# A change to a kernel

A Trainium2 kernel in Tile for eight cores. Each change is traced through the code before it is run; then its result is given, and at the end why.

## The inputs

From the reference program:

~~~python
D_MODEL = 1024
BATCH = 1
SEQ = 512
DEPTH = 1
HEAD_DIM = 64
MOBA_HEADS = 8
NSA_HEADS = 8
NSA_GROUPS = 2
NSA_HPG = NSA_HEADS // NSA_GROUPS
N_HEADS_TOTAL = MOBA_HEADS + NSA_HEADS
MOBA_WIDTH = MOBA_HEADS * HEAD_DIM
NSA_WIDTH = NSA_HEADS * HEAD_DIM
NSA_KV_WIDTH = NSA_GROUPS * HEAD_DIM
MOBA_BLOCK = 256
MOBA_TOPK = 3
CMP_LEN = 32
CMP_STRIDE = 16
CMP_HIDDEN = 256
SEL_BLOCK = 64
SEL_TOPN = 16
WINDOW = 512
NUM_BUCKETS = 32
MAX_DISTANCE = 1024
Q_CHUNK = 64
EPS = 1e-6
NEG = -1e30
BIG = 1e30
SPLIT_SIZES = (MOBA_WIDTH, MOBA_WIDTH, MOBA_WIDTH, MOBA_WIDTH, NSA_WIDTH, NSA_KV_WIDTH, NSA_KV_WIDTH, NSA_KV_WIDTH, NSA_KV_WIDTH, NSA_KV_WIDTH, NSA_KV_WIDTH, 3 * NSA_HEADS, NSA_WIDTH, 2 * D_MODEL)
IN_WIDTH = sum(SPLIT_SIZES)
kernel_name = 'hybrid_moba_nsa_gated_block'
_drawn_inputs = setup_float32
def setup_float32(seed: int = 0) -> dict:
    key = jax.random.key(0)
    ks = jax.random.split(key, 19)
    def normal(k, shape, s):
        return jax.random.normal(k, shape, jnp.float32) * s
    def gain(k, shape):
        return 1.0 + 0.1 * jax.random.normal(k, shape, jnp.float32)
    L = DEPTH
    flat = CMP_LEN * HEAD_DIM
    return {
        'x': normal(ks[0], (BATCH, SEQ, D_MODEL), 1.0),
        'norm_w': gain(ks[1], (L, D_MODEL)),
        'w_in': normal(ks[2], (L, D_MODEL, IN_WIDTH), D_MODEL ** -0.5),
        'q_norm_a': gain(ks[3], (L, HEAD_DIM)),
        'k_norm_a': gain(ks[4], (L, HEAD_DIM)),
        'q_norm_b': gain(ks[5], (L, HEAD_DIM)),
        'k_norm_cmp': gain(ks[6], (L, HEAD_DIM)),
        'k_norm_sel': gain(ks[7], (L, HEAD_DIM)),
        'k_norm_win': gain(ks[8], (L, HEAD_DIM)),
        'cmp_pos_k': normal(ks[9], (L, CMP_LEN, HEAD_DIM), 0.1),
        'cmp_w1_k': normal(ks[10], (L, flat, CMP_HIDDEN), flat ** -0.5),
        'cmp_w2_k': normal(ks[11], (L, CMP_HIDDEN, HEAD_DIM), CMP_HIDDEN ** -0.5),
        'cmp_pos_v': normal(ks[12], (L, CMP_LEN, HEAD_DIM), 0.1),
        'cmp_w1_v': normal(ks[13], (L, flat, CMP_HIDDEN), flat ** -0.5),
        'cmp_w2_v': normal(ks[14], (L, CMP_HIDDEN, HEAD_DIM), CMP_HIDDEN ** -0.5),
        'rel_bias': normal(ks[15], (NUM_BUCKETS, N_HEADS_TOTAL), 0.5),
        'w_branch_a': normal(ks[16], (L, MOBA_WIDTH, D_MODEL), MOBA_WIDTH ** -0.5),
        'w_branch_b': normal(ks[17], (L, NSA_WIDTH, D_MODEL), NSA_WIDTH ** -0.5),
        'w_out': normal(ks[18], (L, D_MODEL, D_MODEL), D_MODEL ** -0.5),
    }
def setup_float32(seed=0):
    import zlib
    import numpy as np
    out = dict(_drawn_inputs(seed))
    spreads = {}
    factors = {'norm_w': 3.103,
     'q_norm_a': 8.0,
     'k_norm_a': 8.0,
     'q_norm_b': 8.0,
     'k_norm_cmp': 8.0,
     'k_norm_sel': 8.0,
     'k_norm_win': 8.0,
     'cmp_pos_k': 8.0,
     'cmp_pos_v': 7.002}
    for name, (base, spread) in spreads.items():
        noise = np.random.default_rng([zlib.crc32(name.encode()), seed]).standard_normal(out[name].shape)
        drawn = base * np.exp(spread * noise) if base else spread * noise
        out[name] = jnp.asarray(drawn.astype(out[name].dtype))
    for name, factor in factors.items():
        out[name] = (out[name] * factor).astype(out[name].dtype)
    return out
def setup_inputs():
    return {k: jnp.asarray(v).astype(jnp.bfloat16) for k, v in setup_float32(0).items()}
~~~

## The kernel

This version passes the check below. Lines that stand in the diff are not repeated here, as marked.

~~~python
import math
import numpy as np
import concourse.bass as bass
from concourse import mybir
from concourse.masks import make_identity
BF = mybir.dt.bfloat16
F16 = mybir.dt.float16
F32 = mybir.dt.float32
ALU = mybir.AluOpType
ACTF = mybir.ActivationFunctionType
AX = mybir.AxisListType
GROUPS = [list(range(8))]
EPS = 1e-6
NEG = -1e30
def input_shard_spec():
    return {}
def _bucket(dist):
    nf = np.maximum(dist, 16).astype(np.float32)
    large = 16 + (np.log(nf / np.float32(16)) / np.float32(math.log(64)) * np.float32(16)).astype(np.int32)
    return np.where(dist < 16, dist, np.minimum(large, 31))
def _bf16(a):
    import ml_dtypes
    return np.ascontiguousarray(a.astype(ml_dtypes.bfloat16))
# ... lines 24 to 43 stand in the diff
        tc.sbuf_pool(name="wts", bufs=1) as wp,
        tc.sbuf_pool(name="act", bufs=1) as ap_,
        tc.sbuf_pool(name="work", bufs=3) as wk,
        tc.psum_pool(name="mm", bufs=4) as pm,
# ... lines 48 to 142 stand in the diff
            S.activation(out=sqj[:], in_=xt[:, i], func=ACTF.Square, accum_out=ss[:])
            rs = wk.tile([128, 1], F32, name="rs")
            rsqrt_mean(rs[:], ss[:], 1, 1.0 / 1024, "rst")
            xn = wk.tile([128, 1024], F16, name="xn")
            V.tensor_scalar(xn[:], xt[:, i], rs[:], None, ALU.mult)
# ... lines 148 to 303 stand in the diff
                    T.transpose(pps[:, j], pr[:, 128 * j : 128 * j + 128], idb[:])
# ... lines 305 to 342 stand in the diff
        pc = wk.tile([128, 4, 31], BF, name="pc")
# ... lines 344 to 350 stand in the diff
            T.transpose(pcps[0:31, i], pc[:, i], idb[:])
        pcT = wk.tile([32, 4, 128], BF, name="pcT")
        V.tensor_copy(pcT[0:31], pcps[0:31])
        for i in range(4):
            T.matmul(oc_ps[:, i], lhsT=pcT[0:31, i], rhs=vcmp[0:31], start=True, stop=True)
# ... lines 356 to 386 stand in the diff
                T.matmul(
                    fps[64 * h : 64 * h + 64],
                    lhsT=mT[:, r],
                    rhs=wout[:, r, 512 * h : 512 * h + 512],
                    start=r == 0,
                    stop=r == 7,
                )
        res = ap_.tile([128, 512], BF, name="res")
        V.tensor_tensor(out=res[:], in0=fps[:], in1=xs[:], op=ALU.add)
        fin = ap_.tile([128, 8, 512], BF, name="fin")
        with tc.collective(replica_groups=GROUPS, shared_outs=[fin[:]], sems=1) as cc:
            (recv,) = cc.sems
            inc = cc.remote_dma_broadcast_einops(fin[:], res[:], remote_sem=recv, repeat="R p f -> S p R f")
            cc.wait_inc(recv, inc, acquire=[fin[:]])
        for h in range(2):
            nc.sync.dma_start(
                out=out[0].rearrange("(r t) (h c) -> h t r c", t=64, h=2)[h], in_=fin[64 * h : 64 * h + 64]
            )
~~~

## The check

Each version is built for the chip and then run in the instruction-level simulator with its race detector on. The run must end, and the outputs must be finite and agree with the reference within bounds. A version can fail by a data race, a semaphore race, a deadlock, NaN or inf, wrong values, a read of memory that it has not written, or a refusal by the build. The simulator fills memory that was never written with NaN and refuses most reads of bytes that still belong to an earlier tile. Tile gives a tile its slot at its first write; tiles of one tag take their slots in the order in which the code first writes them, while other ready work may be reordered; a deadlock over slots is found when the kernel is built. The race detector takes semaphore waits and drains, with what follows from them, as order. Queue order serves between TensorE's matmuls and transposes, except in the row-tile case below; on another engine it does not order a compute instruction's write after an earlier compute instruction's read, whatever the distance. It also counts as data races, when nothing orders them, two engines on one PSUM bank and 32-partition quadrant, reads included; two matmuls from different row tiles of one tiling mode into one bank and quadrant; and two Pool instructions in which different Q7 cores both read or both write the same 16 partitions, the cores being counted from each operand's start partition. A wait on an engine's compute instruction covers its earlier compute instructions. Most reads of SBUF or PSUM bytes last written under another tensor's name are refused, padding included.

## Change 1, to the kernel above

~~~diff
--- before.py
+++ after.py
@@ -24,20 +24,21 @@
 def kernel(tc, ins, outs):
     nc = tc.nc
     out = outs[0]
-    pid = nc.sync.partition_id()
-    grp = pid // 4
+    V, S, P, T = nc.vector, nc.scalar, nc.gpsimd, nc.tensor
     x = ins["x"]
     w_in = ins["w_in"]
+    pid = nc.sync.partition_id()
+    pid_p = nc.gpsimd.partition_id()
+    pid_v = nc.vector.partition_id()
     onehot = np.zeros((32, 512), np.float32)
-    dist = 511 - np.arange(512)
-    onehot[_bucket(dist), np.arange(512)] = 1.0
+    onehot[_bucket(511 - np.arange(512)), np.arange(512)] = 1.0
     onehot_d = nc.inline_tensor(_bf16(onehot), name="onehot")
-    flip_d = nc.inline_tensor(_bf16(np.eye(128, dtype=np.float32)[::-1]), name="flip")
     t = np.arange(512)
-    cm = np.where((np.arange(31) * 16 + 31)[None] <= t[:, None], 0.0, NEG).astype(np.float32)
-    cmask_d = nc.inline_tensor(np.ascontiguousarray(cm.reshape(4, 128, 31).transpose(1, 0, 2)), name="cmask")
-    rowv = (t >= 31).astype(np.float32).reshape(4, 128).T
-    rowv_d = nc.inline_tensor(np.ascontiguousarray(rowv), name="rowvalid")
+    cst = np.zeros((128, 128), np.float32)
+    cmn = np.where((np.arange(31) * 16 + 31)[None] <= t[:, None], 0.0, NEG).astype(np.float32)
+    cst[:, 0:124] = cmn.reshape(4, 128, 31).transpose(1, 0, 2).reshape(128, 124)
+    cst[:, 124:128] = (t >= 31).astype(np.float32).reshape(4, 128).T
+    cst_d = nc.inline_tensor(cst, name="cst")
     bias_dram = nc.dram_tensor("bias_scratch", [2, 640], BF)
     with (
         tc.sbuf_pool(name="const", bufs=1) as cp,
@@ -48,95 +49,88 @@
         tc.psum_pool(name="tp", bufs=2) as pt,
         tc.psum_pool(name="pv", bufs=2) as pv,
     ):
-        V, S, P, T = nc.vector, nc.scalar, nc.gpsimd, nc.tensor
         xt = ap_.tile([128, 4, 1024], BF, name="xt")
         xr = x[0].rearrange("(k p) c -> p k c", p=128)
-        nw = cp.tile([128, 8], BF, name="nw")
-        w1s = wp.tile([128, 8, 5, 64], BF, name="w1s")
-        wkv = wp.tile([128, 8, 6, 64], BF, name="wkv")
-        wzg = wp.tile([128, 8, 67], BF, name="wzg")
-        wgm = wp.tile([128, 8, 2, 128], BF, name="wgm")
         wi = w_in[0].rearrange("(k p) c -> p k c", p=128)
-        nc.sync.dma_start(out=xt[:, 0], in_=xr[:, 0])
-        nc.sync.dma_start(out=nw[:], in_=ins["norm_w"][0].rearrange("(k p) -> p k", p=128))
-        for s, c0 in enumerate((0, 512, 1024, 1536, 2048)):
-            nc.sync.dma_start(out=w1s[:, :, s], in_=wi[:, :, bass.ds(pid * 64 + c0, 64)])
-        for k in range(1, 4):
-            nc.sync.dma_start(out=xt[:, k], in_=xr[:, k])
-        for s in range(6):
-            nc.sync.dma_start(out=wkv[:, :, s], in_=wi[:, :, bass.ds(grp * 64 + (2560 + 128 * s), 64)])
-        nc.sync.dma_start(out=wzg[:, :, 0:64], in_=wi[:, :, bass.ds(pid * 64 + 3352, 64)])
-        nc.sync.dma_start(out=wzg[:, :, 64:67], in_=wi[:, :, bass.ds(pid * 3 + 3328, 3)])
-        for a in range(2):
-            nc.sync.dma_start(out=wgm[:, :, a], in_=wi[:, :, bass.ds(pid * 128 + (3864 + 1024 * a), 128)])
-        gains = cp.tile([128, 6], BF, name="gains")
-        for h in range(2):
-            for j, nme in enumerate(("q_norm_a", "k_norm_a", "q_norm_b", "k_norm_sel", "k_norm_win", "k_norm_cmp")):
-                S.dma_start(out=gains[64 * h : 64 * h + 64, j : j + 1], in_=ins[nme][0, :, None])
+        wkv = wp.tile([128, 8, 128], BF, name="wkv")
+        wown = wp.tile([128, 8, 387], BF, name="wown")
+        wgm = wp.tile([128, 8, 256], BF, name="wgm")
+        for k in range(4):
+            S.dma_start(out=xt[:, k], in_=xr[:, k])
+        nc.sync.dma_start(out=wkv[:], in_=wi[:, :, bass.ds(pid * 128 + 2560, 128)])
+        for s, c0 in enumerate((0, 2048, 512, 1024, 1536, 3352)):
+            nc.sync.dma_start(out=wown[:, :, 64 * s : 64 * s + 64], in_=wi[:, :, bass.ds(pid * 64 + c0, 64)])
+        nc.sync.dma_start(out=wown[:, :, 384:387], in_=wi[:, :, bass.ds(pid * 3 + 3328, 3)])
+        par = cp.tile([24, 128], BF, name="par")
+        P.dma_start(out=par[0:8], in_=ins["norm_w"][0].rearrange("(k p) -> k p", p=128))
+        for j, nme in enumerate(("q_norm_a", "k_norm_a", "q_norm_b", "k_norm_sel", "k_norm_win", "k_norm_cmp")):
+            P.dma_start(
+                out=par[8 + j : 9 + j, :].rearrange("o (h d) -> o h d", h=2),
+                in_=ins[nme][:, None, :].broadcast_to([1, 2, 64]),
+            )
         relb = cp.tile([32, 2], BF, name="relb")
         rb = ins["rel_bias"].rearrange("b (s h) -> b s h", s=2)
-        nc.sync.dma_start(out=relb[:], in_=rb[:, :, bass.ds(pid, 1)].rearrange("b s h -> b (s h)"))
+        P.dma_start(out=relb[:], in_=rb[:, :, bass.ds(pid_p, 1)].rearrange("b s h -> b (s h)"))
         oh = cp.tile([32, 512], BF, name="oh")
-        S.dma_start(out=oh[:], in_=onehot_d[:, :])
-        cmask = cp.tile([128, 4, 31], F32, name="cmask")
-        S.dma_start(out=cmask[:], in_=cmask_d[:, :, :])
-        rowvt = cp.tile([128, 4], F32, name="rowvt")
-        S.dma_start(out=rowvt[:], in_=rowv_d[:, :])
-        post = cp.tile([32, 128], BF, name="post")
-        S.dma_start(out=post[:, 0:64], in_=ins["cmp_pos_k"][0])
-        S.dma_start(out=post[:, 64:128], in_=ins["cmp_pos_v"][0])
-        w1c = wp.tile([128, 32, 256], BF, name="w1c")
-        nc.sync.dma_start(out=w1c[0:64], in_=ins["cmp_w1_k"][0].rearrange("(l d) h -> d l h", d=64))
-        nc.sync.dma_start(out=w1c[64:128], in_=ins["cmp_w1_v"][0].rearrange("(l d) h -> d l h", d=64))
+        P.dma_start(out=oh[:], in_=onehot_d[:, :])
+        cstt = cp.tile([128, 128], F32, name="cstt")
+        P.dma_start(out=cstt[:], in_=cst_d[:, :])
+        lj_p = pid_p % 4
+        for b, nme in enumerate(("cmp_pos_k", "cmp_pos_v")):
+            P.dma_start(out=par[16:24, 64 * b : 64 * b + 64], in_=ins[nme][0, bass.ds(lj_p * 8, 8), :])
+        cmask = cstt[:, 0:124].rearrange("p (a b) -> p a b", a=4)
+        rowvt = cstt[:, 124:128]
+        nc.sync.dma_start(out=wgm[:], in_=wi[:, :, bass.ds(pid * 256 + 3864, 256)])
+        w1c = wp.tile([128, 8, 256], BF, name="w1c")
         w2c = wp.tile([128, 2, 2, 64], BF, name="w2c")
+        lj = pid % 4
+        for b, nme in enumerate(("cmp_w1_k", "cmp_w1_v")):
+            nc.sync.dma_start(
+                out=w1c[64 * b : 64 * b + 64],
+                in_=ins[nme][0, bass.ds(lj * 512, 512), :].rearrange("(l d) h -> d l h", d=64),
+            )
         nc.sync.dma_start(out=w2c[:, 0], in_=ins["cmp_w2_k"][0].rearrange("(a p) d -> p a d", p=128))
         nc.sync.dma_start(out=w2c[:, 1], in_=ins["cmp_w2_v"][0].rearrange("(a p) d -> p a d", p=128))
-        wab = wp.tile([128, 8, 1024], BF, name="wab")
-        nc.sync.dma_start(out=wab[0:64], in_=ins["w_branch_a"][0].rearrange("(r d) n -> d r n", d=64))
-        nc.sync.dma_start(out=wab[64:128], in_=ins["w_branch_b"][0].rearrange("(r d) n -> d r n", d=64))
-        wout = wp.tile([128, 8, 1024], BF, name="wout")
-        nc.sync.dma_start(out=wout[:], in_=ins["w_out"][0].rearrange("(r p) n -> p r n", p=128))
-        xs = wp.tile([128, 512], BF, name="xs")
-        for h in range(2):
-            nc.sync.dma_start(out=xs[64 * h : 64 * h + 64, :], in_=x[0, bass.ds(pid * 64, 64), 512 * h : 512 * h + 512])
         idf = cp.tile([128, 128], F16, name="idf")
         make_identity(nc, idf[:])
         idb = cp.tile([128, 128], BF, name="idb")
         V.tensor_copy(idb[:], idf[:])
         flip = cp.tile([128, 128], BF, name="flip")
-        S.dma_start(out=flip[:], in_=flip_d[:, :])
+        P.memset(flip[:], 0.0)
+        P.affine_select(
+            out=flip[:], in_=flip[:], compare_op=ALU.not_equal, fill=1.0, base=-127, pattern=[[1, 128]], channel_multiplier=1
+        )
         mhalf = cp.tile([128, 8], F32, name="mhalf")
         V.memset(mhalf[:], -0.5)
-        g32 = cp.tile([128, 6], F32, name="g32")
-        V.tensor_copy(g32[:], gains[:])
-        V.tensor_scalar(g32[:, 0:1], g32[:, 0:1], 0.125, None, ALU.mult)
-        V.tensor_scalar(g32[:, 2:3], g32[:, 2:3], 0.125, None, ALU.mult)
-        nw32 = cp.tile([128, 8], F32, name="nw32")
-        V.tensor_copy(nw32[:], nw[:])
+        parps = pt.tile([128, 24], BF, name="tp")
+        T.transpose(parps[:], par[:], idb[0:24, 0:24])
+        part = cp.tile([128, 24], F32, name="part")
+        V.tensor_copy(part[:], parps[:])
+        nw32 = part[:, 0:8]
+        posT = part[:, 16:24]
+        gk = cp.tile([128, 4], F32, name="gk")
+        for j, (q, k) in enumerate(((8, 9), (10, 11), (10, 12), (10, 13))):
+            V.scalar_tensor_tensor(gk[:, j : j + 1], part[:, q : q + 1], 0.125, part[:, k : k + 1], ALU.mult, ALU.mult)
         bps = pm.tile([2, 512], F32, name="mm")
         T.matmul(bps[:], lhsT=relb[:], rhs=oh[:], start=True, stop=True)
         bsb = cp.tile([2, 640], BF, name="bsb")
         V.memset(bsb[:, 512:640], NEG)
         V.tensor_copy(bsb[:, 0:512], bps[:])
-        nc.sync.dma_start(out=bias_dram[:, :], in_=bsb[:])
+        P.dma_start(out=bias_dram[:, :], in_=bsb[:])
         ub = cp.tile([128, 2, 512], BF, name="ub")
         ubr = cp.tile([128, 2, 512], BF, name="ubr")
         for h in range(2):
-            src = bass.AP(bias_dram, 640 * h, [[1, 128], [1, 512]])
-            nc.sync.dma_start(out=ubr[:, h], in_=src)
+            P.dma_start(out=ubr[:, h], in_=bass.AP(bias_dram, 640 * h, [[1, 128], [1, 512]]))
             ups = pm.tile([128, 512], F32, name="mm")
             T.matmul(ups[:], lhsT=flip[:], rhs=ubr[:, h], start=True, stop=True)
             V.tensor_copy(ub[:, h], ups[:])
-        posps = pt.tile([128, 128], BF, name="tp")
-        T.transpose(posps[:, 0:32], post[:], idb[0:32, 0:32])
-        posT = cp.tile([128, 32], BF, name="posT")
-        V.tensor_copy(posT[:], posps[:, 0:32])
         def rsqrt_mean(dst, ss, n, scale, tmp_name):
             tmp = wk.tile([128, 8], F32, name=tmp_name)
             p = ss.shape[0]
             V.tensor_scalar(tmp[0:p, 0:n], ss, scale, EPS, ALU.mult, ALU.add)
             P.tensor_tensor(out=dst, in0=tmp[0:p, 0:n], in1=mhalf[0:p, 0:n], op=ALU.pow)
         hT = ap_.tile([128, 8, 512], F16, name="hT")
+        kvps = pv.tile([128, 4, 2, 64], F32, name="pv")
         for i in range(4):
             sqj = wk.tile([128, 1024], BF, name="sqj")
             ss = wk.tile([128, 1], F32, name="ss")
@@ -148,156 +142,88 @@
             hps = pt.tile([128, 8, 128], F16, name="tp")
             for k in range(8):
                 T.transpose(hps[:, k], xn[:, 128 * k : 128 * k + 128], idf[:])
+            tok = slice(128 * i, 128 * i + 128)
+            for k in range(5, 8):
+                S.activation(out=hT[:, k, tok], in_=hps[:, k], func=ACTF.Copy, scale=nw32[:, k : k + 1])
             V.tensor_tensor(
-                out=hT[:, :, 128 * i : 128 * i + 128],
-                in0=hps[:],
-                in1=nw32[:, :, None].broadcast_to([128, 8, 128]),
-                op=ALU.mult,
-            )
-        vall = ap_.tile([128, 4, 3, 64], BF, name="vall")
+                out=hT[:, 0:5, tok], in0=hps[:, 0:5], in1=nw32[:, 0:5, None].broadcast_to([128, 5, 128]), op=ALU.mult
+            )
+            for k in range(8):
+                T.matmul(kvps[:, i], lhsT=hT[:, k, tok], rhs=wkv[:, k], start=k == 0, stop=k == 7)
+        kvs = ap_.tile([128, 2, 4, 256], F16, name="kvs")
+        V.tensor_copy(
+            kvs[:, :, 0].rearrange("p g (t d) -> p g t d", t=4), kvps[:].rearrange("p t g d -> p g t d")
+        )
+        V.tensor_copy(kvs[:, :, 1:4], kvs[:, :, 0:1].broadcast_to([128, 2, 3, 256]))
+        kvr = ap_.tile([128, 8, 4, 64], F16, name="kvr")
+        with tc.collective(replica_groups=GROUPS, shared_outs=[kvr[:]], sems=1) as cc:
+            (recv,) = cc.sems
+            inc = cc.remote_dma_broadcast_einops(
+                kvr[:].rearrange("p r t d -> p r (t d)"),
+                kvs[:].rearrange("p g s f -> p (g s) f"),
+                remote_sem=recv,
+                rearrange="R p S f -> S p R f",
+            )
+            cc.wait_inc(recv, inc, acquire=[kvr[:]])
+        wab = wp.tile([128, 8, 1024], BF, name="wab")
+        nc.sync.dma_start(out=wab[0:64], in_=ins["w_branch_a"][0].rearrange("(r d) n -> d r n", d=64))
+        nc.sync.dma_start(out=wab[64:128], in_=ins["w_branch_b"][0].rearrange("(r d) n -> d r n", d=64))
+        wout = wp.tile([128, 8, 1024], BF, name="wout")
+        nc.sync.dma_start(out=wout[:], in_=ins["w_out"][0].rearrange("(r p) n -> p r n", p=128))
+        xs = wp.tile([128, 512], BF, name="xs")
+        for h in range(2):
+            nc.sync.dma_start(out=xs[64 * h : 64 * h + 64, :], in_=x[0, bass.ds(pid * 64, 64), 512 * h : 512 * h + 512])
+        vall = ap_.tile([128, 4, 64], BF, name="vall")
         zs = ap_.tile([128, 4, 2, 64], F32, name="zs")
         tg = ap_.tile([128, 4, 3], F32, name="tg")
-        lowT = ap_.tile([64, 4, 512], F16, name="lowT")
-        upT = ap_.tile([128, 2, 512], F16, name="upT")
-        for i in range(4):
-            g1 = pm.tile([128, 8, 64], F32, name="mm")
-            g2 = pm.tile([128, 256], F32, name="mm")
+        qT = ap_.tile([128, 512], F16, name="qT")
+        kaT = ap_.tile([64, 512], F16, name="kaT")
+        qkn = ap_.tile([128, 4, 3, 64], F16, name="qkn")
+        for i in range(4):
+            tok = slice(128 * i, 128 * i + 128)
+            g1 = pm.tile([128, 512], F32, name="mm")
             for k in range(8):
-                lh = hT[:, k, 128 * i : 128 * i + 128]
-                st, sp = k == 0, k == 7
-                T.matmul(g1[:, 0:5], lhsT=lh, rhs=w1s[:, k], start=st, stop=sp)
-            for k in range(8):
-                lh = hT[:, k, 128 * i : 128 * i + 128]
-                st, sp = k == 0, k == 7
-                T.matmul(g2[:, 0:256], lhsT=lh, rhs=wkv[:, k, 2:6], start=st, stop=sp)
-            g3 = pm.tile([128, 128], F32, name="mm")
-            for k in range(8):
-                lh = hT[:, k, 128 * i : 128 * i + 128]
-                st, sp = k == 0, k == 7
-                T.matmul(g3[:, 0:67], lhsT=lh, rhs=wzg[:, k], start=st, stop=sp)
-            raw = wk.tile([128, 5, 64], F32, name="raw")
-            V.tensor_copy(raw[:, 0:2], g1[:, 0:2])
-            V.tensor_copy(raw[:, 2], g1[:, 4])
-            V.tensor_copy(raw[:, 3], g2[:, 0:64])
-            V.tensor_copy(raw[:, 4], g2[:, 128:192])
-            sq = wk.tile([128, 5, 64], F32, name="sq")
-            S.activation(out=sq[:], in_=raw[:], func=ACTF.Square)
-            s5 = wk.tile([128, 5], F32, name="s5")
-            V.tensor_reduce(s5[:], sq[:], AX.X, ALU.add)
-            r5 = wk.tile([128, 5], F32, name="r5")
-            rsqrt_mean(r5[:], s5[:], 5, 1.0 / 64, "rst")
-            qn = wk.tile([128, 8, 64], F16, name="qn")
-            V.tensor_tensor(
-                out=qn[:, 0:5], in0=raw[:], in1=r5[:, :, None].broadcast_to([128, 5, 64]), op=ALU.mult
-            )
-            V.tensor_copy(qn[:, 5], qn[:, 2])
-            V.tensor_copy(qn[:, 6], qn[:, 3])
-            tps = pt.tile([128, 6, 128], F16, name="tp")
-            tok = slice(128 * i, 128 * i + 128)
-            for j, src in enumerate((0, 1, 2, 4)):
-                T.transpose(tps[0:64, j], qn[:, src], idf[:])
-            T.transpose(tps[:, 4], qn[:, 4:6], idf[:])
-            T.transpose(tps[:, 5], qn[:, 5:7], idf[:])
-            for j, gi in enumerate((0, 1, 2, 4)):
-                V.tensor_scalar(lowT[:, j, tok], tps[0:64, j], g32[0:64, gi : gi + 1], None, ALU.mult)
-            for j, gi in enumerate((2, 3)):
-                V.tensor_scalar(upT[64:128, j, tok], tps[64:128, 4 + j], g32[64:128, gi : gi + 1], None, ALU.mult)
-            S.copy(vall[:, i, 0], g1[:, 2])
-            S.copy(vall[:, i, 1], g2[:, 64:128])
-            S.copy(vall[:, i, 2], g2[:, 192:256])
+                T.matmul(g1[:, 0:387], lhsT=hT[:, k, tok], rhs=wown[:, k], start=k == 0, stop=k == 7)
+            q3 = g1[:, 0:192].rearrange("p (a d) -> p a d", d=64)
+            sq = wk.tile([128, 3, 64], F32, name="sq")
+            S.activation(out=sq[:], in_=q3, func=ACTF.Square)
             th = wk.tile([128, 131], F32, name="th")
-            S.activation(out=th[:, 0:64], in_=g1[:, 3], func=ACTF.Tanh, scale=0.5)
-            S.activation(out=th[:, 64:131], in_=g3[:, 0:67], func=ACTF.Tanh, scale=0.5)
-            V.scalar_tensor_tensor(zs[:, i, 0], th[:, 0:64], 1.0, g1[:, 3], ALU.add, ALU.mult)
-            V.scalar_tensor_tensor(zs[:, i, 1], th[:, 64:128], 1.0, g3[:, 0:64], ALU.add, ALU.mult)
+            S.activation(out=th[:], in_=g1[:, 256:387], func=ACTF.Tanh, scale=0.5)
+            S.copy(vall[:, i], g1[:, 192:256])
+            s3 = wk.tile([128, 3], F32, name="s3")
+            V.tensor_reduce(s3[:], sq[:], AX.X, ALU.add)
+            r3 = wk.tile([128, 3], F32, name="r3")
+            rsqrt_mean(r3[:], s3[:], 3, 1.0 / 64, "rst")
+            V.tensor_tensor(out=qkn[:, i], in0=q3, in1=r3[:, :, None].broadcast_to([128, 3, 64]), op=ALU.mult)
+            V.scalar_tensor_tensor(zs[:, i], th[:, 0:128], 1.0, g1[:, 256:384], ALU.add, ALU.mult)
             V.tensor_scalar(tg[:, i], th[:, 128:131], 1.0, None, ALU.add)
-        kvps = pm.tile([128, 512], F32, name="mm")
-        for k in range(8):
-            T.matmul(kvps[:], lhsT=wkv[:, k, 0:2], rhs=hT[:, k], start=k == 0, stop=k == 7)
-        kvp = ap_.tile([128, 2, 32, 16], F16, name="kvp")
-        for h in range(2):
-            V.tensor_tensor(
-                out=kvp[:, h],
-                in0=kvps[:].rearrange("p (c l) -> p c l", l=16),
-                in1=posT[:, None, 16 * h : 16 * h + 16].broadcast_to([128, 32, 16]),
-                op=ALU.add,
-            )
-        hid = [pm.tile([128, 2, 32], F32, name="mm") for _ in range(2)]
-        for b in range(2):
-            pb = slice(64 * b, 64 * b + 64)
-            for hh in range(2):
-                for l in range(32):
-                    h, lo = divmod(l, 16)
-                    T.matmul(
-                        hid[b][:, hh, 0:31],
-                        lhsT=w1c[pb, l, 128 * hh : 128 * hh + 128],
-                        rhs=kvp[pb, h, h : h + 31, lo],
-                        start=l == 0,
-                        stop=l == 31,
-                    )
-        hx = ap_.tile([128, 4, 32], F32, name="hx")
-        V.memset(hx[:], 0.0)
-        for b in range(2):
-            V.tensor_copy(hx[:, 2 * b : 2 * b + 2, 0:31], hid[b][:, :, 0:31])
-        hu = ap_.tile([128, 4, 32], F32, name="hu")
-        V.tensor_tensor(out=hu[:], in0=hx[:], in1=hx[:], op=ALU.mult)
-        V.tensor_scalar(hu[:], hu[:], 0.044715, 1.0, ALU.mult, ALU.add)
-        V.tensor_tensor(out=hu[:], in0=hu[:], in1=hx[:], op=ALU.mult)
-        hth = ap_.tile([128, 4, 32], F32, name="hth")
-        S.activation(out=hth[:], in_=hu[:], func=ACTF.Tanh, scale=math.sqrt(2.0 / math.pi))
-        hg = ap_.tile([128, 4, 32], F16, name="hg")
-        V.scalar_tensor_tensor(hg[:], hth[:], 1.0, hx[:], ALU.add, ALU.mult)
-        cps = pm.tile([32, 2, 64], F32, name="mm")
-        for b in range(2):
-            for hh in range(2):
-                T.matmul(cps[0:31, b], lhsT=hg[:, 2 * b + hh, 0:31], rhs=w2c[:, b, hh], start=hh == 0, stop=hh == 1)
-        vcmp = ap_.tile([32, 64], BF, name="vcmp")
-        V.tensor_scalar(vcmp[0:31], cps[0:31, 1], 0.5, None, ALU.mult)
-        kcr = ap_.tile([32, 64], F32, name="kcr")
-        V.tensor_scalar(kcr[0:31], cps[0:31, 0], 0.5, None, ALU.mult)
-        kcs = ap_.tile([32, 64], F32, name="kcs")
-        ssk = ap_.tile([32, 1], F32, name="ssk")
-        S.activation(out=kcs[0:31], in_=kcr[0:31], func=ACTF.Square, accum_out=ssk[0:31])
-        rk = ap_.tile([32, 1], F32, name="rk")
-        rsqrt_mean(rk[0:31], ssk[0:31], 1, 1.0 / 64, "rst")
-        kcn = ap_.tile([32, 128], F16, name="kcn")
-        V.memset(kcn[:, 0:64], 0.0)
-        V.tensor_scalar(kcn[0:31, 64:128], kcr[0:31], rk[0:31], None, ALU.mult)
-        kcps = pt.tile([128, 32], F16, name="tp")
-        T.transpose(kcps[:, 0:31], kcn[0:31, :], idf[0:31, 0:31])
-        kcT = ap_.tile([128, 32], F16, name="kcT")
-        V.tensor_scalar(kcT[64:128, 0:31], kcps[64:128, 0:31], g32[64:128, 5:6], None, ALU.mult)
-        gsend = ap_.tile([128, 2, 512], BF, name="gsend")
-        for a in range(2):
-            gps = pm.tile([128, 512], F32, name="mm")
-            for k in range(8):
-                T.matmul(gps[:], lhsT=wgm[:, k, a], rhs=hT[:, k], start=k == 0, stop=k == 7)
-            S.activation(out=gsend[:, a], in_=gps[:], func=ACTF.Tanh, scale=0.5)
-        grecv = ap_.tile([128, 8, 2, 64], BF, name="grecv")
-        with tc.collective(replica_groups=GROUPS, shared_outs=[grecv[:]], sems=1) as cc:
-            (recv,) = cc.sems
-            inc = cc.remote_dma_broadcast_einops(
-                grecv[:], gsend[:], remote_sem=recv, rearrange="R p a (S t) -> S p R a t"
-            )
-            cc.wait_inc(recv, inc, acquire=[grecv[:]])
+            tps = pt.tile([128, 2, 128], F16, name="tp")
+            T.transpose(tps[:, 0], qkn[:, i, 0:2], idf[:])
+            T.transpose(tps[0:64, 1], qkn[:, i, 2], idf[:])
+            V.tensor_copy(qT[:, tok], tps[:, 0])
+            S.activation(out=kaT[:, tok], in_=tps[0:64, 1], func=ACTF.Copy, scale=gk[0:64, 0:1])
         rsum = ap_.tile([128, 4, 4], F32, name="rsum")
-        o_ps = {}
-        def attend(branch, qT, kT, vsrc, bias):
+        rinv = ap_.tile([128, 4, 4], F32, name="rinv")
+        ysb = ap_.tile([128, 2, 4, 64], BF, name="ysb")
+        def attend(branch, qTv, kTv, vv, bias):
             ops = pv.tile([128, 4, 64], F32, name="pv")
             for i in range(4):
                 n = 128 * (i + 1)
                 sps = pm.tile([128, 512], F32, name="mm")
-                T.matmul(sps[:, 0:n], lhsT=qT[:, 128 * i : 128 * i + 128], rhs=kT[:, 0:n], start=True, stop=True)
+                T.matmul(sps[:, 0:n], lhsT=qTv[:, 128 * i : 128 * i + 128], rhs=kTv[:, 0:n], start=True, stop=True)
                 sb = wk.tile([128, 512], F32, name="sb")
-                mx = wk.tile([128, 1], F32, name="mx")
+                nm = wk.tile([128, 1], F32, name="nm")
                 V.tensor_tensor_reduce(
-                    sb[:, 0:n], sps[:, 0:n], bias[:, 384 - 128 * i : 512], 1.0, -3e38, ALU.add, ALU.max, mx[:]
+                    sb[:, 0:n], sps[:, 0:n], bias[:, 384 - 128 * i : 512], -1.0, 3e38, ALU.add, ALU.min, nm[:]
                 )
-                nm = wk.tile([128, 1], F32, name="nm")
-                V.tensor_scalar(nm[:], mx[:], -1.0, None, ALU.mult)
                 pr = wk.tile([128, 512], BF, name="pr")
                 S.activation(
-                    out=pr[:, 0:n], in_=sb[:, 0:n], func=ACTF.Exp, bias=nm[:], accum_out=rsum[:, i, branch : branch + 1]
+                    out=pr[:, 0:n],
+                    in_=sb[:, 0:n],
+                    func=ACTF.Exp,
+                    bias=nm[:],
+                    scale=-1.0,
+                    accum_out=rsum[:, i, branch : branch + 1],
                 )
                 pps = pt.tile([128, 4, 128], BF, name="tp")
                 for j in range(i + 1):
@@ -305,38 +231,129 @@
                 pT = wk.tile([128, 4, 128], BF, name="pT")
                 V.tensor_copy(pT[:, 0 : i + 1], pps[:, 0 : i + 1])
                 for j in range(i + 1):
-                    T.matmul(ops[:, i], lhsT=pT[:, j], rhs=vall[:, j, vsrc], start=j == 0, stop=j == i)
+                    T.matmul(ops[:, i], lhsT=pT[:, j], rhs=vv[:, j], start=j == 0, stop=j == i)
             return ops
-        rinv = ap_.tile([128, 4, 4], F32, name="rinv")
-        ysb = ap_.tile([128, 4, 2, 64], BF, name="ysb")
-        oa_ps = attend(0, lowT[:, 0], lowT[:, 1], 0, ub[:, 0])
+        ysend = ap_.tile([128, 512], BF, name="ysend")
+        yrecv = ap_.tile([128, 8, 64], BF, name="yrecv")
+        def send_y(b):
+            pb = slice(64 * b, 64 * b + 64)
+            yps = pt.tile([128, 4, 128], BF, name="tp")
+            for i in range(4):
+                T.transpose(yps[pb, i], ysb[:, b, i], idb[:])
+            V.tensor_copy(ysend[pb], yps[pb].rearrange("p a b -> p (a b)"))
+            with tc.collective(replica_groups=GROUPS, shared_outs=[yrecv[pb]], sems=1) as cc:
+                (recv,) = cc.sems
+                inc = cc.remote_dma_broadcast_einops(
+                    yrecv[pb], ysend[pb], remote_sem=recv, rearrange="R p (S t) -> S p R t"
+                )
+                cc.wait_inc(recv, inc, acquire=[yrecv[pb]])
+        oa_ps = attend(0, qT[0:64], kaT[:], vall, ub[:, 0])
         V.reciprocal(rinv[:, :, 0], rsum[:, :, 0])
         ta = wk.tile([128, 4, 64], F32, name="ta")
         V.tensor_tensor(out=ta[:], in0=oa_ps[:], in1=rinv[:, :, 0:1].broadcast_to([128, 4, 64]), op=ALU.mult)
-        V.scalar_tensor_tensor(ysb[:, :, 0], ta[:], 0.25, zs[:, :, 0], ALU.mult, ALU.mult)
-        os_ps = attend(1, upT[64:128, 0], upT[64:128, 1], 1, ub[:, 1])
+        V.scalar_tensor_tensor(ysb[:, 0], ta[:], 0.25, zs[:, :, 0], ALU.mult, ALU.mult)
+        sqk = ap_.tile([128, 2, 4, 64], F32, name="sqk")
+        S.activation(out=sqk[:], in_=kvr[:, 2:6:2], func=ACTF.Square)
+        s8 = ap_.tile([128, 8], F32, name="s8")
+        V.tensor_reduce(s8[:], sqk[:].rearrange("p a t d -> p (a t) d"), AX.X, ALU.add)
+        r8 = ap_.tile([128, 8], F32, name="r8")
+        rsqrt_mean(r8[:], s8[:], 8, 1.0 / 64, "rst")
+        kn = ap_.tile([128, 2, 4, 64], F16, name="kn")
+        for a in range(2):
+            V.tensor_tensor(
+                out=kn[:, a],
+                in0=kvr[:, 2 + 2 * a],
+                in1=r8[:, 4 * a : 4 * a + 4, None].broadcast_to([128, 4, 64]),
+                op=ALU.mult,
+            )
+        nkT = ap_.tile([128, 2, 512], F16, name="nkT")
+        for a in range(2):
+            kps = pt.tile([128, 512], F16, name="tp")
+            for i in range(4):
+                T.transpose(kps[64:128, 128 * i : 128 * i + 128], kn[:, a, i], idf[:])
+            V.tensor_scalar(nkT[64:128, a], kps[64:128], gk[64:128, 1 + a : 2 + a], None, ALU.mult)
+        kcps = pt.tile([128, 528], F16, name="tp")
+        for i in range(4):
+            for b in range(2):
+                T.transpose(kcps[64 * b : 64 * b + 64, 128 * i : 128 * i + 128], kvr[:, b, i], idf[:])
+        win = ap_.tile([128, 31, 8], F16, name="win")
+        lv = pid_v % 4
+        V.tensor_tensor(
+            out=win[:],
+            in0=kcps[:, bass.ds(lv * 8, 496)].rearrange("p (c l) -> p c l", l=16)[:, :, 0:8],
+            in1=posT[:, None, :].broadcast_to([128, 31, 8]),
+            op=ALU.add,
+        )
+        hp = ap_.tile([128, 4, 31], F16, name="hp")
+        for b in range(2):
+            pb = slice(64 * b, 64 * b + 64)
+            hid = pm.tile([128, 2, 32], F32, name="mm")
+            for hh in range(2):
+                for l in range(8):
+                    T.matmul(
+                        hid[:, hh, 0:31],
+                        lhsT=w1c[pb, l, 128 * hh : 128 * hh + 128],
+                        rhs=win[pb, :, l],
+                        start=l == 0,
+                        stop=l == 7,
+                    )
+            V.tensor_copy(hp[:, 2 * b : 2 * b + 2], hid[:, :, 0:31])
+        hr = ap_.tile([128, 8, 124], F16, name="hr")
+        with tc.collective(replica_groups=GROUPS, shared_outs=[hr[:]], sems=1) as cc:
+            (recv,) = cc.sems
+            inc = cc.remote_dma_broadcast_einops(
+                hr[:], hp[:].rearrange("p a c -> p (a c)"), remote_sem=recv, repeat="R p f -> S p R f"
+            )
+            cc.wait_inc(recv, inc, acquire=[hr[:]])
+        send_y(0)
+        os_ps = attend(1, qT[64:128], nkT[64:128, 0], kvr[:, 3], ub[:, 1])
         V.reciprocal(rinv[:, :, 1], rsum[:, :, 1])
         V.tensor_tensor(out=rinv[:, :, 1], in0=rinv[:, :, 1], in1=tg[:, :, 1], op=ALU.mult)
         acc = ap_.tile([128, 4, 64], F32, name="acc")
         V.tensor_tensor(out=acc[:], in0=os_ps[:], in1=rinv[:, :, 1:2].broadcast_to([128, 4, 64]), op=ALU.mult)
-        ow_ps = attend(2, lowT[:, 2], lowT[:, 3], 2, ub[:, 1])
-        V.reciprocal(rinv[:, :, 2], rsum[:, :, 2])
-        V.tensor_tensor(out=rinv[:, :, 2], in0=rinv[:, :, 2], in1=tg[:, :, 2], op=ALU.mult)
-        t2 = wk.tile([128, 4, 64], F32, name="ta")
-        V.tensor_tensor(out=t2[:], in0=ow_ps[:], in1=rinv[:, :, 2:3].broadcast_to([128, 4, 64]), op=ALU.mult)
-        V.tensor_tensor(out=acc[:], in0=acc[:], in1=t2[:], op=ALU.add)
+        hx = ap_.tile([128, 124], F32, name="hx")
+        V.tensor_reduce(
+            hx[:], hr[:, bass.ds((pid_v // 4) * 4, 4), :].rearrange("p r f -> p f r"), AX.X, ALU.add
+        )
+        hu = ap_.tile([128, 124], F32, name="hu")
+        V.tensor_tensor(out=hu[:], in0=hx[:], in1=hx[:], op=ALU.mult)
+        V.tensor_scalar(hu[:], hu[:], 0.044715, 1.0, ALU.mult, ALU.add)
+        V.tensor_tensor(out=hu[:], in0=hu[:], in1=hx[:], op=ALU.mult)
+        hth = ap_.tile([128, 124], F32, name="hth")
+        S.activation(out=hth[:], in_=hu[:], func=ACTF.Tanh, scale=math.sqrt(2.0 / math.pi))
+        hg = ap_.tile([128, 4, 31], F16, name="hg")
+        V.scalar_tensor_tensor(hg[:].rearrange("p a c -> p (a c)"), hth[:], 1.0, hx[:], ALU.add, ALU.mult)
+        cps = pm.tile([32, 2, 64], F32, name="mm")
+        for b in range(2):
+            for hh in range(2):
+                T.matmul(cps[0:31, b], lhsT=hg[:, 2 * b + hh], rhs=w2c[:, b, hh], start=hh == 0, stop=hh == 1)
+        ckv = ap_.tile([32, 2, 64], F32, name="ckv")
+        V.tensor_scalar(ckv[0:31], cps[0:31], 0.5, None, ALU.mult)
+        vcmp = ap_.tile([32, 64], BF, name="vcmp")
+        V.tensor_copy(vcmp[0:31], ckv[0:31, 1])
+        kcs = ap_.tile([32, 64], F32, name="kcs")
+        ssk = ap_.tile([32, 1], F32, name="ssk")
+        S.activation(out=kcs[0:31], in_=ckv[0:31, 0], func=ACTF.Square, accum_out=ssk[0:31])
+        rk = ap_.tile([32, 1], F32, name="rk")
+        rsqrt_mean(rk[0:31], ssk[0:31], 1, 1.0 / 64, "rst")
+        kcn = ap_.tile([32, 64], F16, name="kcn")
+        V.tensor_scalar(kcn[0:31], ckv[0:31, 0], rk[0:31], None, ALU.mult)
+        kcp2 = pt.tile([128, 32], F16, name="tp")
+        T.transpose(kcp2[64:128, 0:31], kcn[0:31], idf[0:31, 0:31])
+        kcT = ap_.tile([128, 32], F16, name="kcT")
+        V.tensor_scalar(kcT[64:128, 0:31], kcp2[64:128, 0:31], gk[64:128, 3:4], None, ALU.mult)
         oc_ps = pv.tile([128, 4, 64], F32, name="pv")
         sps = pm.tile([128, 4, 32], F32, name="mm")
         for i in range(4):
             T.matmul(
                 sps[:, i, 0:31],
-                lhsT=upT[64:128, 0, 128 * i : 128 * i + 128],
+                lhsT=qT[64:128, 128 * i : 128 * i + 128],
                 rhs=kcT[64:128, 0:31],
                 start=True,
                 stop=True,
             )
         sc = wk.tile([128, 4, 31], F32, name="sc")
-        V.tensor_tensor(out=sc[:], in0=sps[:, :, 0:31], in1=cmask[:], op=ALU.add)
+        V.tensor_tensor(out=sc[:], in0=sps[:, :, 0:31], in1=cmask, op=ALU.add)
         mc = wk.tile([128, 4], F32, name="mc")
         V.tensor_reduce(mc[:], sc[:], AX.X, ALU.max)
         V.tensor_tensor(out=sc[:], in0=sc[:], in1=mc[:, :, None].broadcast_to([128, 4, 31]), op=ALU.subtract)
@@ -344,7 +361,7 @@
         S.activation(out=pc[:], in_=sc[:], func=ACTF.Exp)
         V.tensor_reduce(rsum[:, :, 3], pc[:], AX.X, ALU.add)
         V.reciprocal(rinv[:, :, 3], rsum[:, :, 3])
-        V.tensor_tensor(out=rinv[:, :, 3], in0=rinv[:, :, 3], in1=rowvt[:], op=ALU.mult)
+        V.tensor_tensor(out=rinv[:, :, 3], in0=rinv[:, :, 3], in1=rowvt, op=ALU.mult)
         V.tensor_tensor(out=rinv[:, :, 3], in0=rinv[:, :, 3], in1=tg[:, :, 0], op=ALU.mult)
         pcps = pt.tile([32, 4, 128], BF, name="tp")
         for i in range(4):
@@ -356,31 +373,43 @@
         t3 = wk.tile([128, 4, 64], F32, name="ta")
         V.tensor_tensor(out=t3[:], in0=oc_ps[:], in1=rinv[:, :, 3:4].broadcast_to([128, 4, 64]), op=ALU.mult)
         V.tensor_tensor(out=acc[:], in0=acc[:], in1=t3[:], op=ALU.add)
-        V.scalar_tensor_tensor(ysb[:, :, 1], acc[:], 0.125, zs[:, :, 1], ALU.mult, ALU.mult)
-        yps = pt.tile([128, 4, 128], BF, name="tp")
-        for i in range(4):
-            T.transpose(yps[:, i], ysb[:, i], idb[:])
-        ysend = ap_.tile([128, 512], BF, name="ysend")
-        V.tensor_copy(ysend[:], yps[:].rearrange("p a b -> p (a b)"))
-        yrecv = ap_.tile([128, 8, 64], BF, name="yrecv")
-        with tc.collective(replica_groups=GROUPS, shared_outs=[yrecv[:]], sems=1) as cc:
+        ow_ps = attend(2, qT[64:128], nkT[64:128, 1], kvr[:, 5], ub[:, 1])
+        V.reciprocal(rinv[:, :, 2], rsum[:, :, 2])
+        V.tensor_tensor(out=rinv[:, :, 2], in0=rinv[:, :, 2], in1=tg[:, :, 2], op=ALU.mult)
+        t2 = wk.tile([128, 4, 64], F32, name="ta")
+        V.tensor_tensor(out=t2[:], in0=ow_ps[:], in1=rinv[:, :, 2:3].broadcast_to([128, 4, 64]), op=ALU.mult)
+        V.tensor_tensor(out=acc[:], in0=acc[:], in1=t2[:], op=ALU.add)
+        V.scalar_tensor_tensor(ysb[:, 1], acc[:], 0.125, zs[:, :, 1], ALU.mult, ALU.mult)
+        gsend = ap_.tile([128, 2, 512], BF, name="gsend")
+        for a in range(2):
+            gps = pm.tile([128, 512], F32, name="mm")
+            for k in range(8):
+                T.matmul(gps[:], lhsT=wgm[:, k, 128 * a : 128 * a + 128], rhs=hT[:, k], start=k == 0, stop=k == 7)
+            S.activation(out=gsend[:, a], in_=gps[:], func=ACTF.Tanh, scale=0.5)
+        grecv = ap_.tile([128, 8, 2, 64], BF, name="grecv")
+        with tc.collective(replica_groups=GROUPS, shared_outs=[grecv[:]], sems=1) as cc:
             (recv,) = cc.sems
             inc = cc.remote_dma_broadcast_einops(
-                yrecv[:], ysend[:], remote_sem=recv, rearrange="R p (S t) -> S p R t"
-            )
-            cc.wait_inc(recv, inc, acquire=[yrecv[:]])
+                grecv[:], gsend[:], remote_sem=recv, rearrange="R p a (S t) -> S p R a t"
+            )
+            cc.wait_inc(recv, inc, acquire=[grecv[:]])
+        send_y(1)
         aps = pm.tile([128, 8, 64], F32, name="mm")
         bps2 = pm.tile([128, 8, 64], F32, name="mm")
-        for n in range(8):
-            for r in range(8):
-                T.matmul(aps[:, n], lhsT=wab[0:64, r, 128 * n : 128 * n + 128], rhs=yrecv[0:64, r], start=r == 0, stop=r == 7)
-                T.matmul(bps2[:, n], lhsT=wab[64:128, r, 128 * n : 128 * n + 128], rhs=yrecv[64:128, r], start=r == 0, stop=r == 7)
+        for b, ps in enumerate((aps, bps2)):
+            pb = slice(64 * b, 64 * b + 64)
+            for n in range(8):
+                for r in range(8):
+                    T.matmul(ps[:, n], lhsT=wab[pb, r, 128 * n : 128 * n + 128], rhs=yrecv[pb, r], start=r == 0, stop=r == 7)
         mT = ap_.tile([128, 8, 64], BF, name="mT")
         m1 = ap_.tile([128, 8, 64], F32, name="m1")
         m2 = ap_.tile([128, 8, 64], F32, name="m2")
-        V.scalar_tensor_tensor(m1[:], grecv[:, :, 0], 1.0, aps[:], ALU.add, ALU.mult)
-        V.scalar_tensor_tensor(m2[:], grecv[:, :, 1], 1.0, bps2[:], ALU.add, ALU.mult)
-        V.tensor_tensor(out=mT[:], in0=m1[:], in1=m2[:], op=ALU.add)
+        gv = grecv[:].rearrange("p r a t -> p (r a) t")
+        V.scalar_tensor_tensor(m1[:], gv[:, 0:8], 1.0, aps[:], ALU.add, ALU.mult)
+        for h in range(2):
+            hs = slice(4 * h, 4 * h + 4)
+            V.scalar_tensor_tensor(m2[:, hs], gv[:, 8 + 4 * h : 12 + 4 * h], 1.0, bps2[:, hs], ALU.add, ALU.mult)
+            V.tensor_tensor(out=mT[:, hs], in0=m1[:, hs], in1=m2[:, hs], op=ALU.add)
         fps = pm.tile([128, 512], F32, name="mm")
         for r in range(8):
             for h in range(2):
~~~

### Trace

1. Diff in order.
- Host constants: `cmask` and `rowvalid` merge into `cst` [128,128]; `flip_d` goes; `pid_p` and `pid_v` are added.
- Loads: `wkv` becomes [128,8,128] per core, `wown` is [128,8,387], `wgm` is [128,8,256], `w1c` is [128,8,256]. A new `par` [24,128] holds norm weights, gains and positions. Small loads move to Pool.
- `flip` comes from memset plus `affine_select`. One transpose gives `parps`, copied to `part`; `gk` folds gains.
- First loop: the `hT` scaling is split between ScalarE and VectorE; `kvps` (tag pv) and a collective into `kvr` are added.
- Second loop: one `g1` of 387 columns; `qT`, `kaT`.
- `attend` negates scores. `send_y` does each half of `yrecv`.
- New `kn` and `nkT` hold the received keys; `kcps`, `win`, `hp`, `hr` split the compression over four cores.
- Tail: `gsend` moves, and `gv` reindexes the gates.

2. Constants. `cst[:, 0:124]` and `cst[:, 124:128]` fill all 128 columns, and `cstt` is loaded whole. `cmask` views columns 0–123 as 4 by 31. For `flip`, the value is -127 + p + j; where it is nonzero the zero stays, and at j = 127 - p the fill 1.0 goes in. That is the reversed identity of the old `flip_d`. This closes.

3. Weight columns. The split offsets are 0, 512, 1024, 1536, 2048, then six NSA widths of 128 from 2560, gates at 3328, z at 3352, merge gates at 3864. Core 0 loads 2560–2687 and core 5 loads 3200–3327. Cores 6 and 7 load 3328–3583, in bounds but unused later. `wown` holds q_a, q_b, k_a, v_a, z_a, z_b and three gates: 6·64 + 3 = 387. `q3` is columns 0–191, v is 192–255, the tanh input is 256–386. All agree.

4. `par`: who writes each of its 24 rows?
- `P.dma_start(out=par[0:8], ...)` writes rows 0–7.
- `out=par[8 + j : 9 + j, :]` runs with j from `enumerate` over six names: j = 0 writes row 8, j = 3 writes row 11, j = 5 writes row 13.
- `P.dma_start(out=par[16:24, 64 * b : 64 * b + 64], ...)` with b = 0 and 1 writes rows 16–23, both halves.

The written rows are 0–13 and 16–23. Rows 14 and 15 have no writer: there is no memset of `par`, and no hunk writes it elsewhere.

5. Does anything read rows 14 and 15? `T.transpose(parps[:], par[:], idb[0:24, 0:24])` takes the whole [24,128] tile as operand, so partitions 14 and 15 are read. The tile comes from pool `const` with one slot, and the kernel has put nothing into those bytes under this name. The next line, `V.tensor_copy(part[:], parps[:])`, carries columns 14 and 15 into `part`. The later uses are `part[:, 0:8]`, columns 8–13 and `part[:, 16:24]`, so columns 14 and 15 reach no result if the transpose only moves data. The Trainium skill's tensor engine page describes a transpose as a matmul with the data and an identity as operands; if the simulator multiplied, NaN times zero would spread to every column. Either way the read of unwritten bytes is in the code. It is unconditional, on every core and every schedule.

6. Is it met early? The transpose depends on the small Pool loads and `idb` only, and precedes `nw32`, which scales `hT`. Every matmul fed by `hT`, and thus every collective, comes after it through data.

7. `kvps` writes four regions of one bank. For i = 0 the group k = 0..7 finishes before i = 1 opens with start, which clears bits, not data. The groups are sequential, so sums stay. `hps` is read by ScalarE (k 5–7) and VectorE (k 0–4) in one bank; Tile orders same-bank accesses of two engines, so no collision follows.

8. Collective into `kvr`: the send view `p (g s) f` gives destination S = 4g + s, so core S gets group S // 4, and slot r holds segment r. `kvr[:, 2:6:2]` is k_sel and k_win; slots 3 and 5 are the values. `kvs[:, :, 1:4]` is filled from slot 0 before the send. Closed.

9. `kcps` is [128,528] with columns 0–511 written. Does `win` reach columns 512 and up? With `lv` = 3 the slice starts at 24 and spans 496 to column 520, in bounds of 528. The actual elements are 24 + 16c + l with c ≤ 30 and l ≤ 7, so the last is 24 + 480 + 7 = 511. Unwritten columns are inside the slice but not in the final access pattern, unlike `par`.

10. Compression sum. Core lj uses positions 8·lj to 8·lj+7 and the matching 512 rows of w1; the window start 16c + 8·lj matches. `hid` is a fresh bank per b, so the two row tiles do not share one. `hr` slots from 4·(pid//4) are summed over r. `hp` writes all 124 values. `hg` index 2b+hh agrees with `w2c[:, b, hh]`.

11. `attend`: scale -1 with min and init 3e38 gives nm = -max and sb = -(s+b); Exp with scale -1 and bias nm returns s+b-max. `gk` carries 0.125 times q gain times k gain once, on the key side: columns 0 k_a, 1 sel, 2 win, 3 cmp, matching rows 9, 11, 12 and 13.

12. Tail. Core R's gate columns are 256R to 256R+255, so `(r a)` runs over blocks 0–15: 0–7 for the first branch, 8–15 for the second, in halves of four. `send_y` writes and reads only `pb` partitions of `yps`. PSUM pools total 4 + 2 + 2 = 8 banks. Nothing further is found.

13. Weighing: the arithmetic, collectives and bank use trace through. The one fault is certain and early: the transpose of `par[:]` takes in rows 14 and 15, which no line writes. The forecast is a failure as a read of never-written memory; NaN reported on the way is the nearest alternative label for the same bytes.

Verdict before the run: it reads memory that it has not written, or goes out of bounds (chance of passing: 7 in 100).

### Result

The version produced NaN or inf.

~~~text
concourse.bass_interp.WorkerFailure: Worker process crashed during simulation: 1 (exit code 1), 2 (exit code 1), 4 (exit code 1), 5 (exit code 1), 6 (exit code 1), 7 (exit code 1), 8 (exit code 1)
Worker 1 raised bass_rust.NonfiniteError: tp_174 has 256 nan elements, 8.333333333333332%
(The other workers' errors are in this exception's `raised`, and on stderr.)
~~~

## Why change 1 failed

Another version passed the same check. Against the failing version:

~~~diff
--- before.py
+++ after.py
@@ -61,7 +61,7 @@
         for s, c0 in enumerate((0, 2048, 512, 1024, 1536, 3352)):
             nc.sync.dma_start(out=wown[:, :, 64 * s : 64 * s + 64], in_=wi[:, :, bass.ds(pid * 64 + c0, 64)])
         nc.sync.dma_start(out=wown[:, :, 384:387], in_=wi[:, :, bass.ds(pid * 3 + 3328, 3)])
-        par = cp.tile([24, 128], BF, name="par")
+        par = cp.tile([22, 128], BF, name="par")
         P.dma_start(out=par[0:8], in_=ins["norm_w"][0].rearrange("(k p) -> k p", p=128))
         for j, nme in enumerate(("q_norm_a", "k_norm_a", "q_norm_b", "k_norm_sel", "k_norm_win", "k_norm_cmp")):
             P.dma_start(
@@ -77,7 +77,7 @@
         P.dma_start(out=cstt[:], in_=cst_d[:, :])
         lj_p = pid_p % 4
         for b, nme in enumerate(("cmp_pos_k", "cmp_pos_v")):
-            P.dma_start(out=par[16:24, 64 * b : 64 * b + 64], in_=ins[nme][0, bass.ds(lj_p * 8, 8), :])
+            P.dma_start(out=par[14:22, 64 * b : 64 * b + 64], in_=ins[nme][0, bass.ds(lj_p * 8, 8), :])
         cmask = cstt[:, 0:124].rearrange("p (a b) -> p a b", a=4)
         rowvt = cstt[:, 124:128]
         nc.sync.dma_start(out=wgm[:], in_=wi[:, :, bass.ds(pid * 256 + 3864, 256)])
@@ -102,12 +102,12 @@
         )
         mhalf = cp.tile([128, 8], F32, name="mhalf")
         V.memset(mhalf[:], -0.5)
-        parps = pt.tile([128, 24], BF, name="tp")
-        T.transpose(parps[:], par[:], idb[0:24, 0:24])
-        part = cp.tile([128, 24], F32, name="part")
+        parps = pt.tile([128, 22], BF, name="tp")
+        T.transpose(parps[:], par[:], idb[0:22, 0:22])
+        part = cp.tile([128, 22], F32, name="part")
         V.tensor_copy(part[:], parps[:])
         nw32 = part[:, 0:8]
-        posT = part[:, 16:24]
+        posT = part[:, 14:22]
         gk = cp.tile([128, 4], F32, name="gk")
         for j, (q, k) in enumerate(((8, 9), (10, 11), (10, 12), (10, 13))):
             V.scalar_tensor_tensor(gk[:, j : j + 1], part[:, q : q + 1], 0.125, part[:, k : k + 1], ALU.mult, ALU.mult)
~~~

`par` is a [24,128] tile. Its DMAs write `par[0:8]`, then `par[8 + j : 9 + j, :]` for j = 0 to 5 (rows 8–13), then `par[16:24, ...]`. Rows 14 and 15 have no writer, so in the simulator they hold its NaN fill. `T.transpose(parps[:], par[:], idb[0:24, 0:24])` reads all 24 rows and puts those two in columns 14 and 15 of `parps`.

That is 2 × 128 = 256 of 128 × 24 = 3072 elements, 8.333 %, which is the message's count for the `tp`-tagged tile. The deciding rule, that unwritten memory is NaN and NaN on the way fails, comes from the check. The missing writer comes from the code.

The repair shrinks `par`, `parps`, the slice of `idb` and `part` to 22 and moves the positions to `par[14:22]` and `posT = part[:, 14:22]`. The rows are then 8 + 6 + 8 = 22, all written. The unwritten read is gone rather than masked.

In the failing version, later lines use only `part[:, 0:8]`, columns 8–13 and `part[:, 16:24]`. If a chip's transpose likewise only moves data, the two stale rows would land in columns that nothing uses, and only the checker would object; the Trainium skill's PSUM page has transposes writing the input dtype uncast, which does not settle it, and no chip run is shown.

The trace in hindsight. Steps 4 and 5 decided it: rows 14 and 15 unwritten, then read by the whole-tile transpose. Recounted: 14 + 8 = 22 written rows of 24, `win` ending at 24 + 480 + 7 = 511, `wown` at 387 columns, PSUM at 4 + 2 + 2 = 8 banks. A wrong wording is in step 13, "a failure as a read of never-written memory": the report was NaN in the transpose's output, which the step kept only as the nearest alternative. Step 5 left open whether NaN "would spread to every column"; the message's 256 elements are exactly two columns, so in the simulator it did not spread. Steps 7 to 12 covered places that the repair leaves unchanged, in a version that passed. No step rested on left-out lines.

To carry over. When several small loads are packed into one tile and an instruction then takes the whole tile, add up the row ranges that the loads write and compare them with the tile's height; a gap left for a round offset is still read.
